# A change to a kernel

A Trainium2 kernel in Tile. Each change is traced through the code before it is run; then its result is given, and at the end why.

## The inputs

From the reference program:

~~~python
D_MODEL = 4096
BATCH = 1
SEQ = 256
DEPTH = 1
GRID_W = 64
CTX_LEN = 256
HEAD_DIM = 128
D_ATT = D_MODEL // 2
N_Q_HEADS = D_ATT // HEAD_DIM
N_KV_HEADS = N_Q_HEADS // 4
Q_PER_KV = N_Q_HEADS // N_KV_HEADS
D_KV = N_KV_HEADS * HEAD_DIM
D_LRU = D_MODEL // 2
LRU_BLOCKS = 16
LRU_BLOCK_DIM = D_LRU // LRU_BLOCKS
CONV_WIDTH = 4
CONV_PAD = (2, 1)
LRU_C = 8.0
ROPE_THETA = 10000.0
Q_BLOCK = 128
D_MIX = D_ATT + D_LRU
D_IN = D_ATT + 2 * D_KV + D_ATT + D_LRU + D_LRU
SPLITS = (D_ATT, D_ATT + D_KV, D_ATT + 2 * D_KV, 2 * D_ATT + 2 * D_KV, 2 * D_ATT + 2 * D_KV + D_LRU)
EPS = 1e-6
kernel_name = "hymba_rglru_gqa_dit_layer"
_drawn_inputs = setup_inputs
def setup_inputs(seed: int = 0) -> dict:
    key = jax.random.key(seed)
    ks = jax.random.split(key, 20)
    f32 = jnp.float32
    nrm = lambda k, shape, s: jax.random.normal(k, shape, f32) * s
    a0 = jax.random.uniform(ks[16], (DEPTH, 2, D_LRU), f32, 0.9, 0.999)
    a_base = a0 ** (1.0 / LRU_C)
    lam = jnp.log(a_base) - jnp.log1p(-a_base)
    return {
        "x": nrm(ks[0], (BATCH, SEQ, D_MODEL), 1.0),
        "c": nrm(ks[1], (BATCH, D_MODEL), 1.0),
        "ctx": nrm(ks[2], (BATCH, CTX_LEN, D_MODEL), 1.0),
        "c_ctx": nrm(ks[3], (D_MODEL,), 1.0),
        "w_ada": nrm(ks[4], (DEPTH, D_MODEL, 3 * D_MODEL), D_MODEL ** -0.5),
        "b_ada": nrm(ks[5], (DEPTH, 3 * D_MODEL), 0.01),
        "norm_w": 1.0 + nrm(ks[6], (DEPTH, D_MODEL), 0.01),
        "w_in": nrm(ks[7], (DEPTH, D_MODEL, D_IN), D_MODEL ** -0.5),
        "q_norm_w": 1.0 + nrm(ks[8], (DEPTH, HEAD_DIM), 0.01),
        "k_norm_w": 1.0 + nrm(ks[9], (DEPTH, HEAD_DIM), 0.01),
        "conv_w": nrm(ks[10], (DEPTH, CONV_WIDTH, D_LRU), CONV_WIDTH ** -0.5),
        "conv_b": nrm(ks[11], (DEPTH, D_LRU), 0.01),
        "lru_wa": nrm(ks[12], (DEPTH, 2, LRU_BLOCKS, LRU_BLOCK_DIM, LRU_BLOCK_DIM), LRU_BLOCK_DIM ** -0.5),
        "lru_ba": nrm(ks[13], (DEPTH, 2, D_LRU), 0.01),
        "lru_wx": nrm(ks[14], (DEPTH, 2, LRU_BLOCKS, LRU_BLOCK_DIM, LRU_BLOCK_DIM), LRU_BLOCK_DIM ** -0.5),
        "lru_bx": nrm(ks[15], (DEPTH, 2, D_LRU), 0.01),
        "lru_lambda": lam,
        "out_norm_att": 1.0 + nrm(ks[17], (DEPTH, D_ATT), 0.01),
        "out_norm_lru": 1.0 + nrm(ks[18], (DEPTH, D_LRU), 0.01),
        "w_out": nrm(ks[19], (DEPTH, D_MIX, D_MODEL), D_MIX ** -0.5),
    }
def setup_inputs(seed=0):
    import zlib
    import numpy as np
    out = dict(_drawn_inputs(seed))
    spreads = {}
    factors = {'b_ada': 4.221,
     'norm_w': 8.0,
     'q_norm_w': 8.0,
     'k_norm_w': 8.0,
     'conv_b': 8.0,
     'lru_ba': 64.0,
     'lru_bx': 64.0,
     'out_norm_att': 63.911,
     'out_norm_lru': 63.83}
    for name, (base, spread) in spreads.items():
        noise = np.random.default_rng([zlib.crc32(name.encode()), seed]).standard_normal(out[name].shape)
        drawn = base * np.exp(spread * noise) if base else spread * noise
        out[name] = __import__('jax').numpy.asarray(drawn.astype(out[name].dtype))
    for name, factor in factors.items():
        out[name] = (out[name] * factor).astype(out[name].dtype)
    return out
~~~

## The kernel

This version passes the check below. Parts that the changes do not touch are left out, as marked.

~~~python
import math
from contextlib import ExitStack
import concourse.bass as bass
import concourse.tile as tile
from concourse import mybir
from concourse._compat import with_exitstack
F32 = mybir.dt.float32
F32R = mybir.dt.float32r
AF = mybir.ActivationFunctionType
ALU = mybir.AluOpType
AX = mybir.AxisListType
D = 4096
SEQ = 256
CTX = 256
NT = SEQ + CTX
KT = D // 128
G = 4
NG = KT // G
HD = 128
NKV = 4
QPK = 4
NH = 16
D_ATT = 2048
D_KV = 512
D_LRU = 2048
NB = 16
EPS = 1e-6
C_Q, C_K, C_V, C_GA, C_XL, C_GL = 0, 2048, 2560, 3072, 5120, 7168
RAW = 6
MOD_V = 0
GATE_EVENTS = (28, 4, 4, 4, 4, 2, 2, 2, 2, 4, 4, 2, 0, 11, 11, 11, 11, 11, 11, 11, 5)
NCONST = 128 + 2 + 4 * 128
@with_exitstack
def kernel_body(
    ctx: ExitStack,
    tc: tile.TileContext,
    x: bass.AP,
    c: bass.AP,
    cx: bass.AP,
    c_ctx: bass.AP,
    w_ada: bass.AP,
    b_ada: bass.AP,
    norm_w: bass.AP,
# ... lines 44 to 54 left out
    out_norm_lru: bass.AP,
    w_out: bass.AP,
    consts: bass.AP,
    out: bass.AP,
):
    nc = tc.nc
    V, S, T = nc.vector, nc.scalar, nc.tensor
    cp = ctx.enter_context(tc.tile_pool(name="cp", bufs=1))
    h4 = ctx.enter_context(tc.tile_pool(name="h4", bufs=22))
    a8 = ctx.enter_context(tc.tile_pool(name="a8", bufs=6))
    rawp = ctx.enter_context(tc.tile_pool(name="rawp", bufs=RAW))
    hlp = ctx.enter_context(tc.tile_pool(name="hlp", bufs=6))
    lrp = ctx.enter_context(tc.tile_pool(name="lrp", bufs=4))
    t2p = ctx.enter_context(tc.tile_pool(name="t2p", bufs=4))
    gap = ctx.enter_context(tc.tile_pool(name="gap", bufs=1))
    smp = ctx.enter_context(tc.tile_pool(name="smp", bufs=2))
    drp = ctx.enter_context(tc.tile_pool(name="drp", bufs=1, space=bass.MemoryType.DRAM))
    psp = ctx.enter_context(tc.tile_pool(name="psp", bufs=8, space=bass.MemoryType.PSUM))
    ctx.enter_context(tc.manual_schedule())
    def h4t(shape, dt=F32):
        return h4.tile(shape, dt, tag="h4", name="h4t")
    def a8t(shape, dt=F32):
        return a8.tile(shape, dt, tag="a8", name="a8t")
    def t2t(shape, dt=F32):
        return t2p.tile(shape, dt, tag="t2", name="t2t")
    def lrt(shape, dt=F32):
        return lrp.tile(shape, dt, tag="lr", name="lrt")
    def bank():
        return psp.tile([128, 512], F32, tag="ps", name="ps")
    events = []
    def ev(fn, *loads):
        return (fn, loads)
    def play():
        loads = [l for _, ls in events for l in ls]
        tiles, nxt = [], 0
        for fn, ls in events:
            while nxt < len(loads) and len(tiles) < RAW:
                shape, src = loads[nxt]
                raw = rawp.tile(shape, F32, tag="raw", name="raw")
                nc.sync.dma_start(raw, src)
                tiles.append(raw)
                nxt += 1
            mine, tiles = tiles[: len(ls)], tiles[len(ls) :]
            fn(*mine)
    def skew(items, stages):
        out_ = []
        for t in range(len(items) + len(stages) - 1):
            def step(t=t):
                for s in reversed(range(len(stages))):
                    if 0 <= t - s < len(items):
                        stages[s](items[t - s])
            out_.append(ev(step))
        return out_
    def spread(steps, sides):
        total = sum(len(p) for _, p in steps)
        done = [0] * len(sides)
        at = 0
        for pre, pieces in steps:
            events.extend(pre)
            for p in pieces:
                events.append(p)
                at += 1
                for i, (lst, a, b) in enumerate(sides):
                    want = int(len(lst) * min(max((at / total - a) / (b - a), 0.0), 1.0) + 1e-6)
                    events.extend(lst[done[i] : want])
                    done[i] = max(want, done[i])
        for i, (lst, a, b) in enumerate(sides):
            events.extend(lst[done[i] :])
    con = cp.tile([128, 130], F32, name="con")
    ident = con[:, 0:128]
    sel = con[:, 128:130]
    epsc = cp.tile([128, 1], F32, name="epsc")
    ones_c = cp.tile([128, 1], F32, name="ones_c")
    par_t = lrt([128, 512])
    par = par_t[:, 0:384].rearrange("p (i n) -> p i n", i=3)
    cin = par_t[:, 384 : 384 + 2 * KT].rearrange("p (v k) -> p v k", v=2)
    nc.sync.dma_start(cin[:, 0, :], c[0].rearrange("(p k) -> p k", p=128))
    nc.sync.dma_start(cin[:, 1, :], c_ctx.rearrange("(p k) -> p k", p=128))
    sc32 = [lrt([128, KT // 2, 32]) for _ in range(2)]
    sc = cp.tile([128, 2, KT], F32, name="sc")
    tnh = smp.tile([128, 2, KT], F32, tag="cs", bufs=1, name="tnh")
    for i in range(2):
        V.memset(sc32[i], 0.0)
    V.memset(epsc, EPS)
    V.memset(ones_c, 1.0)
    V.memset(par, 0.0)
    S.activation(tnh, cin, AF.Tanh, scale=0.5)
    V.scalar_tensor_tensor(out=tnh, in0=tnh, scalar=1.0, in1=cin, op0=ALU.add, op1=ALU.mult)
    V.tensor_scalar_mul(sc, tnh, 0.5)
    for i in range(2):
        for v in range(2):
            V.tensor_copy(sc32[i][:, :, v], sc[:, v, KT // 2 * i : KT // 2 * i + KT // 2])
    root = cp.tile([128, 1], F32, name="root")
    S.activation(root, epsc, AF.Sqrt)
    parT = cp.tile([128, 3, 128], F32, name="parT")
# ... lines 150 to 155 left out
    lp = cp.tile([128, 2, 32], F32, name="lp")
    rope = cp.tile([128, 2, 2, 128], F32, name="rope")
    gT = cp.tile([128, KT], F32, name="gT")
    st = cp.tile([128, 4, NG], F32, name="st")
    rs = cp.tile([128, 4], F32, name="rs")
    xg, cg = [], []
    def load_stream(dst, src):
        for g in range(NG):
            a = h4t([128, 2, 512])
            nc.sync.dma_start(a, src[0, :, 512 * g : 512 * g + 512].rearrange("(t p) d -> p t d", p=128))
            dst.append(a)
    def load_first_params():
        nc.sync.dma_start(con, consts[:, 0:130])
        nc.sync.dma_start(par[0:96, 0, :], b_ada[0].rearrange("(j p) -> j p", p=128))
        nc.sync.dma_start(par[96:128, 0, :], norm_w[0].rearrange("(j p) -> j p", p=128))
    def load_params():
        nc.sync.dma_start(par[0:16, 1, :], out_norm_att[0].rearrange("(j p) -> j p", p=128))
        nc.sync.dma_start(par[16:32, 1, :], out_norm_lru[0].rearrange("(j p) -> j p", p=128))
        nc.sync.dma_start(par[32:48, 1, :], conv_b[0].rearrange("(j p) -> j p", p=128))
        nc.sync.dma_start(par[48:112, 1, :], conv_w[0].rearrange("k (j p) -> (k j) p", p=128))
        nc.sync.dma_start(par[112:113, 1, :], k_norm_w)
        nc.sync.dma_start(par[0:32, 2, :], lru_ba[0].rearrange("d (j p) -> (d j) p", p=128))
        nc.sync.dma_start(par[32:64, 2, :], lru_bx[0].rearrange("d (j p) -> (d j) p", p=128))
        nc.sync.dma_start(par[64:96, 2, :], lru_lambda[0].rearrange("d (j p) -> (d j) p", p=128))
    def row_stat(s, tiles, g):
        for t in range(2):
            j = t2t([128, 512])
            S.activation(j, tiles[g][:, t], AF.Square, accum_out=st[:, 2 * s + t, g : g + 1])
    def row_rstd(s):
        r = rs[:, 2 * s : 2 * s + 2]
        V.reduce_sum(out=r, in_=st[:, 2 * s : 2 * s + 2], axis=AX.X)
        S.activation(r, r, AF.Sqrt, bias=epsc, scale=1.0 / D)
        V.reciprocal(out=r, in_=r)
    def params(*rows):
        pp = bank()
        for i in rows:
            T.transpose(pp[:, 128 * i : 128 * i + 128], par[:, i, :], ident)
        V.tensor_copy(parT[:, rows[0] : rows[-1] + 1], pp[:, 128 * rows[0] : 128 * rows[-1] + 128].rearrange("p (i n) -> p i n", n=128))
        if rows[0] == 0:
            V.tensor_scalar_add(b_sc, b_sc, 1.0)
        else:
            V.tensor_scalar_mul(parT[:, 2, 0:64], parT[:, 2, 0:64], 0.5)
            V.tensor_scalar_mul(parT[:, 1, 0:32], parT[:, 1, 0:32], 0.5)
    def decay():
        tl = smp.tile([128, 4, 32], F32, tag="cs", bufs=1, name="tl")
# ... lines 201 to 206 left out
        V.tensor_tensor(out=tl[:, 2], in0=tl[:, 1], in1=tl[:, 1], op=ALU.mult)
        V.memset(tl[:, 3], 1.0 / 17.0)
        for k in (15, 13, 11, 9, 7, 5, 3, 1):
            V.tensor_tensor(out=tl[:, 3], in0=tl[:, 3], in1=tl[:, 2], op=ALU.mult)
            V.tensor_scalar_add(tl[:, 3], tl[:, 3], 1.0 / k)
        V.tensor_tensor(out=tl[:, 3], in0=tl[:, 3], in1=tl[:, 1], op=ALU.mult)
        V.tensor_scalar(out=tl[:, 0], in0=tl[:, 0], scalar1=0.0, scalar2=4.0, op0=ALU.max, op1=ALU.mult)
        V.scalar_tensor_tensor(out=lp[:, 0], in0=tl[:, 3], scalar=8.0, in1=tl[:, 0], op0=ALU.mult, op1=ALU.add)
        V.tensor_scalar_mul(lp[:, 1], lp[:, 0], -1.0)
    def rope_events(w):
        tabs = []
        def load():
            tab = lrt([128, 2, 2, 128])
            nc.sync.dma_start(tab.rearrange("p t f d -> p (t f d)"), consts[:, 130:642])
            tabs.append(tab)
            for t in range(2):
                nc.sync.dma_start(rope[:, t, 0], w.to_broadcast([128, 128]))
                rv = rope[:, t, 1].rearrange("p (a h f) -> p a h f", a=2, h=2)
                wv = w.rearrange("o (a h f) -> o a h f", a=2, h=2)
                for a in range(2):
                    for h in range(2):
                        nc.sync.dma_start(rv[:, a, h], wv[:, a, 1 - h].to_broadcast([128, 32]))
        def mul():
            V.tensor_tensor(out=rope, in0=rope, in1=tabs[0], op=ALU.mult)
        return [ev(load), ev(mul)]
    def mod_events(k0, nk, out_):
        n = 128 * nk
        step = 1024 // n
        quads = KT // 4
        evs = []
        for part, col0 in enumerate((128 * k0, D + 128 * k0)):
            on_v = MOD_V if part == 1 and nk == G else 0
            v_quads = [(quads * (2 * i + 1)) // (2 * on_v) for i in range(on_v)]
            p_quads = [q for q in range(quads) if q not in v_quads]
            src = w_ada[0, :, col0 : col0 + n].rearrange("(p k) n -> p k n", p=128)
            d = {}
            def on_vector(w, k, first, d=d, step=step, n=n):
                if first:
                    d["acc"] = [lrt([128, n]) for _ in range(2)]
                for v in range(2):
                    a = d["acc"][v]
                    for i in range(step):
                        s_ = sc[:, v, k + i : k + i + 1]
                        if first and i == 0:
                            V.tensor_scalar_mul(a, w[:, i], s_)
                        else:
                            V.scalar_tensor_tensor(out=a, in0=w[:, i], scalar=s_, in1=a, op0=ALU.mult, op1=ALU.add)
            def on_tensor(*ws, k, d=d, step=step, n=n, p_quads=p_quads):
                if k == 4 * p_quads[0]:
                    d["ps"] = bank()[:, 0:n]
                for i in range(step * len(ws)):
                    quad, q = divmod(k + i, 4)
                    T.matmul(
                        d["ps"][32 * q : 32 * q + 32, :],
                        sc32[(k + i) // (KT // 2)][:, (k + i) % (KT // 2)],
                        ws[i // step][:, i % step],
                        start=quad == p_quads[0],
# ... lines 264 to 266 left out
            k = 0
            while k < KT:
                quad = k // 4
                if quad in v_quads:
                    for kk in range(k, k + 4, step):
                        evs.append(ev(lambda w, kk=kk, f=on_vector, first=kk == 4 * v_quads[0]: f(w, kk, first),
                                      ([128, step, n], src[:, kk : kk + step])))
                    k += 4
                else:
                    m = max(4, step)
                    evs.append(ev(lambda *ws, k=k, f=on_tensor: f(*ws, k=k),
                                  *(([128, step, n], src[:, kk : kk + step]) for kk in range(k, k + m, step))))
                    k += m
            def row(d=d, n=n):
                r = t2t([128, n])
                S.copy(r, d["ps"])
                out_.append((r, d.get("acc")))
            if part == 0:
                evs.append(row)
            else:
                evs.append(row)
        return [e if isinstance(e, tuple) else ev(e) for e in evs]
    hx, hc = [None] * NG, [None] * NG
    abs_ = {}
    def coeff_events(k0, nk, rows):
        d = {}
        def sums():
            po = d["po"] = bank()
            for i, (row, acc) in enumerate(rows):
                for j in range(nk):
                    o, b = 8 * i + 2 * j, slice(128 * j, 128 * j + 128)
                    T.matmul(po[:, o : o + 2], row[:, b], sel, start=True, stop=acc is None, skip_group_check=True)
                    if acc is not None:
                        for v in range(2):
                            T.matmul(po[:, o + v : o + v + 1], acc[v][:, b], ones_c, start=False, stop=v == 1, skip_group_check=True)
        def fin():
            pv = d["po"][:, 0:16].rearrange("p (i j v) -> p i j v", i=2, v=2)[:, :, 0:nk]
            ab = smp.tile([128, 2, G, 2], F32, tag="ab", name="ab")[:, :, 0:nk]
            js = slice(k0, k0 + nk)
            V.tensor_tensor(out=ab[:, 0], in0=pv[:, 0], in1=b_sh[:, js].unsqueeze(2).to_broadcast([128, nk, 2]), op=ALU.add)
            V.tensor_tensor(out=ab[:, 1], in0=pv[:, 1], in1=b_sc[:, js].unsqueeze(2).to_broadcast([128, nk, 2]), op=ALU.add)
            V.tensor_tensor(out=ab[:, 1], in0=ab[:, 1], in1=nw[:, js].unsqueeze(2).to_broadcast([128, nk, 2]), op=ALU.mult)
            abs_[k0] = ab
        return [ev(sums), ev(fin)]
    def scale_rows(k0, nk, ss=(0, 1)):
        g, b = k0 // G, slice(128 * (k0 % G), 128 * (k0 % G + nk))
        for s in ss:
            xs = (xg, cg)[s][g]
            for t in range(2):
                S.activation(xs[:, t, b], xs[:, t, b], AF.Copy, scale=rs[:, 2 * s + t : 2 * s + t + 1])
    def prep_events(k0, nk, ss=(0, 1)):
        d = {}
        def turn(i):
            g, k = divmod(k0 + i, G)
            for s in ss:
                hh_ = (hx, hc)[s]
                if hh_[g] is None:
                    hh_[g] = [h4t([128, G, 256], F32R) for _ in range(2)]
            pt = d["pt", i] = bank()
            for s in ss:
                for t in range(2):
                    j = 2 * s + t
                    T.transpose(pt[:, 128 * j : 128 * j + 128], (xg, cg)[s][g][:, t, 128 * k : 128 * k + 128], ident)
        def modulate(i):
            g, k = divmod(k0 + i, G)
            ht = d["ht", i] = t2t([128, 2, 256])
            pt = d["pt", i]
            for s in ss:
                f = dict(scale=abs_[k0][:, 1, i, s : s + 1], bias=abs_[k0][:, 0, i, s : s + 1])
                S.activation(ht[:, s], pt[:, 256 * s : 256 * s + 256], AF.Identity, **f)
                S.activation((hx, hc)[s][g][0][:, k], pt[:, 256 * s : 256 * s + 256], AF.Identity, **f)
        def rest(i):
            g, k = divmod(k0 + i, G)
            for s in ss:
                hh = (hx, hc)[s][g]
                V.tensor_tensor(out=hh[1][:, k], in0=d["ht", i][:, s], in1=hh[0][:, k].bitcast(F32), op=ALU.subtract)
        return [ev(lambda: scale_rows(k0, nk, ss))] + skew(list(range(nk)), [turn, modulate, rest])
    units = []
    def unit(w_l, k0, kw, c0, cw):
        units.append(dict(load=([128, kw, cw], w_l[128 * k0 : 128 * (k0 + kw), c0 : c0 + cw].rearrange("(k p) n -> p k n", p=128))))
        return len(units) - 1
    def conv(u):
        if u >= len(units):
            return []
        shape, _ = units[u]["load"]
        def split(raw):
            hi = hlp.tile(shape, F32R, tag="hl", name="whi")
            lo = hlp.tile(shape, F32R, tag="hl", name="wlo")
            S.copy(hi, raw)
            V.tensor_tensor(out=lo, in0=raw, in1=hi.bitcast(F32), op=ALU.subtract)
            units[u]["hl"] = (hi, lo)
        return [ev(split, units[u]["load"])]
    def W(u, k, c, n):
        return tuple(p[:, k, c : c + n] for p in units[u]["hl"])
    accs = {}
    def acc_tile(name):
        if name not in accs:
            accs[name] = a8t([128, 4, 512])
        return accs[name]
    def accum(a, ps, k0):
        if k0 == 0:
            V.tensor_copy(a, ps)
        else:
            V.tensor_tensor(out=a, in0=ps, in1=a, op=ALU.add)
    pending = []
    def flush():
        for f in pending:
            f()
        pending.clear()
    def piece(mms, done=None):
        def go():
            mms()
            flush()
            if done is not None:
                pending.append(done)
        return ev(go)
    def kv_pieces(u, k0, nk, cw, c0, s, parts):
        hh_ = (hx, hc)[s]
        out_ = []
# ... lines 386 to 401 left out
            def done(d=d, name=name, cb=cb):
                accum(acc_tile(name)[:, 2 * s : 2 * s + 2, cb : cb + 256], d["ps"].rearrange("p (t n) -> p t n", t=2), k0)
# ... lines 404 to 406 left out
                def both(mms=mms):
                    mms(0)
                    mms(1)
# ... lines 410 to 412 left out
        out_ = []
        for pr in pairs:
            d = {}
            def mms(i0, i1, d=d, pr=pr):
                if i0 == 0:
                    d["ps"] = bank()
                for i in range(i0, i1):
                    g, k = divmod(k0 + i, G)
                    for z in range(3):
                        for j, (cc, b, s) in enumerate(pr):
                            hi, lo = (p[:, k] for p in (hx, hc)[s][g])
                            wh, wl = W(u, i, cc, 128)
                            a, b_ = ((wh, hi), (wh, lo), (wl, hi))[z]
                            f, e = i == 0 and z == 0 and j == 0, i == nk - 1 and z == 2 and j == 1
                            T.matmul(d["ps"][:, 256 * j : 256 * j + 256], a, b_, start=f, stop=e, skip_group_check=True)
            def done(d=d, pr=pr):
                b, s = pr[0][1:]
                a = acc_tile(f"l{b // 4}")
                if pr[0][2] != pr[1][2]:
                    accum(a[:, b % 4], d["ps"], k0)
                else:
                    accum(a[:, b % 4 : b % 4 + 2, 256 * s : 256 * s + 256], d["ps"].rearrange("p (b t) -> p b t", b=2), k0)
# ... lines 435 to 441 left out
    for k0, nk in groups:
# ... lines 443 to 446 left out
        )
    def group_steps(gi, ss):
        k0, nk = groups[gi]
        cw = 1024 // nk
# ... lines 451 to 465 left out
    def with_conv(steps, ahead=2):
        return [(conv(u + ahead), pieces) for u, pieces in steps]
# ... lines 468 to 471 left out
    def first_loads():
        load_first_params()
        load_stream(xg, x)
    events.append(ev(load_first_params))
    events.extend(first[:2])
    events.append(ev(lambda: load_stream(xg, x)))
    events.extend(first[2:5])
    events.append(ev(lambda: (load_stream(cg, cx), load_params())))
    events.extend(first[5:])
    events.append(ev(lambda: params(0)))
    events.extend(rows_ev)
    events.extend(coeff_events(*groups[0], rows0))
    for g in range(NG):
        events.append(ev(lambda g=g: row_stat(0, xg, g)))
    events.append(ev(lambda: row_rstd(0)))
    events.extend(prep_events(*groups[0], (0,)))
    for u in range(3):
        events.extend(conv(u))
    spread([([], p) for _, p in group_steps(0, (0,))], [([ev(lambda g=g: row_stat(1, cg, g)) for g in range(NG)], 0.0, 1.0)])
    events.append(ev(flush))
    events.append(ev(lambda: row_rstd(1)))
    events.extend(prep_events(*groups[0], (1,)))
    gate_q = []
    for gi, gr in enumerate(groups):
        sides = []
        if gi + 1 < len(groups):
            nxt = groups[gi + 1]
            rows = []
# ... lines 500 to 502 left out
        if gi == 1:
            sides.append(([ev(lambda: (params(1, 2), decay()))] + rope_events(k_norm_w), 0.2, 1.0))
        if gi == len(groups) - 1:
            sides.append((gate_q, 0.0, 1.0))
        if gi == 0:
            st0 = group_steps(0, (1,))
            spread([([], st0[0][1]), (conv(3), st0[1][1]), (conv(4), st0[2][1])], sides)
        elif gi == len(groups) - 1:
            last_group = (group_steps(gi, (0, 1)), sides)
        else:
            spread(with_conv(group_steps(gi, (0, 1))), sides)
    def gate_events(j):
        d = {}
        src = w_ada[0, :, 2 * D + 512 * j : 2 * D + 512 * j + 512].rearrange("(p k) n -> p k n", p=128)
        def mul(w, k):
            if k == 0:
                d["acc"] = gap.tile([128, 512], F32, tag="ga", name="gacc")
            for i in range(2):
                s_ = sc[:, 0, k + i : k + i + 1]
                if k + i == 0:
                    V.tensor_scalar_mul(d["acc"], w[:, i], s_)
                else:
                    V.scalar_tensor_tensor(out=d["acc"], in0=w[:, i], scalar=s_, in1=d["acc"], op0=ALU.mult, op1=ALU.add)
        def sums():
            d["pg"] = bank()
            for i in range(4):
                T.matmul(d["pg"][:, i : i + 1], d["acc"][:, 128 * i : 128 * i + 128], ones_c, start=True, stop=True)
        def fin():
            V.tensor_tensor(out=gT[:, 4 * j : 4 * j + 4], in0=d["pg"][:, 0:4], in1=b_ga[:, 4 * j : 4 * j + 4], op=ALU.add)
        return [ev(lambda w, k=k: mul(w, k), ([128, 2, 512], src[:, k : k + 2])) for k in range(0, KT, 2)] + [ev(sums), ev(fin)]
    gate_all = [e for j in range(8) for e in gate_events(j)]
    gate_at = [0]
    def gate_some(i):
        a = gate_at[0]
        gate_at[0] = a + GATE_EVENTS[i]
        return gate_all[a : gate_at[0]]
    gate_q.extend(gate_some(0))
    q_units = [[[unit(w_in[0], G * g + 2 * h, 2, C_Q + 512 * j, 512) for h in range(2)] for g in range(NG)] for j in range(4)]
    def gate_units(c0):
        return [[[unit(w_in[0], G * g, G, c0 + 512 * j + 256 * h, 256) for h in range(2)] for g in range(NG)] for j in range(4)]
    ga_units, gl_units = gate_units(C_GA), gate_units(C_GL)
    o_units = [[[unit(w_out[0], G * g + 2 * h, 2, 512 * j, 512) for h in range(2)] for g in range(NG)] for j in range(8)]
    spread(with_conv(last_group[0]), last_group[1])
    xl_d = drp.tile([4, 128, 4, 512], F32, name="xl_d")
    def spill():
        for i in range(4):
            nc.sync.dma_start(xl_d[i], accs[f"l{i}"])
            accs[f"l{i}"] = None
    def rows_steps(us, left, done):
        ps = []
        steps = []
        for g in range(NG):
            for h in range(2):
                u = us[g][h]
                def mms(t, u=u, g=g, h=h):
                    if g == 0 and h == 0:
                        ps.append(bank())
                    tk = slice(128 * t, 128 * t + 128)
                    for i in range(2):
                        hi, lo = (p[:, 2 * h + i, tk] for p in left[g])
                        wh, wl = W(u, i, 0, 512)
                        f, e = g == 0 and h == 0 and i == 0, g == NG - 1 and h == 1 and i == 1
                        T.matmul(ps[t], hi, wh, start=f, stop=False)
                        T.matmul(ps[t], hi, wl, start=False, stop=False)
                        T.matmul(ps[t], lo, wh, start=False, stop=e)
                end = g == NG - 1 and h == 1
                steps.append([u, [
                    piece(lambda mms=mms: mms(0), (lambda: done(0, ps)) if end else None),
                    piece(lambda mms=mms: mms(1), (lambda: done(1, ps)) if end else None),
                ]])
        return steps
    def cols_steps(us, done):
        ps = []
        steps = []
        for g in range(NG):
            for h in range(2):
                u = us[g][h]
                def mms(m, u=u, g=g, h=h):
                    if g == 0 and m == 0:
                        ps.append(bank())
                    o = ps[h][:, 256 * m : 256 * m + 256]
                    for k in range(G):
                        hi, lo = (p[:, k] for p in hx[g])
                        wh, wl = W(u, k, 128 * m, 128)
                        f, e = g == 0 and k == 0 and m == 0, g == NG - 1 and k == G - 1 and m == 1
                        T.matmul(o, wh, hi, start=f, stop=False, skip_group_check=True)
                        T.matmul(o, wh, lo, start=False, stop=False, skip_group_check=True)
                        T.matmul(o, wl, hi, start=False, stop=e, skip_group_check=True)
                end = g == NG - 1
                steps.append([u, [
                    piece(lambda mms=mms: mms(0)),
                    piece(lambda mms=mms: mms(1), (lambda h=h: done(h, ps[h])) if end else None),
                ]])
        return steps
    def norm_cols(ss):
        S.activation(ss, ss, AF.Sqrt, bias=epsc, scale=1.0 / HD)
        V.reciprocal(out=ss, in_=ss)
    def sum_squares(src, ss):
        for n in range(4):
            j = t2t([128, 128])
            S.activation(j, src[:, n], AF.Square, accum_out=ss[:, n : n + 1])
    def scale_heads(src, ss, dst):
        V.tensor_tensor(out=dst, in0=src, in1=ss.unsqueeze(2).to_broadcast([128, 4, 128]), op=ALU.mult)
    def rotate(a, t):
        o = t2t([128, 4, 128])
        av = a.rearrange("p n (a h f) -> p n a h f", a=2, h=2)
        ov = o.rearrange("p n (a h f) -> p n a h f", a=2, h=2)
        sv = rope[:, t, 1].rearrange("p (a h f) -> p a h f", a=2, h=2)
        for ax in range(2):
            for h in range(2):
                V.tensor_tensor(
                    out=ov[:, :, ax, h], in0=av[:, :, ax, 1 - h],
                    in1=sv[:, ax, h].unsqueeze(1).to_broadcast([128, 4, 32]), op=ALU.mult,
                )
        V.tensor_tensor(out=a, in0=a, in1=rope[:, t, 0].unsqueeze(1).to_broadcast([128, 4, 128]), op=ALU.mult)
        V.tensor_tensor(out=a, in0=a, in1=o, op=ALU.add)
    res = {}
    def key_events():
        d = {}
        def kv(t):
            return accs["k"][:, t].rearrange("p (n d) -> p n d", n=4)
        def start():
            d["ss"] = smp.tile([128, 4, 4], F32, tag="ss", name="ss")
            for t in range(4):
                sum_squares(kv(t), d["ss"][:, t])
        def norm():
            norm_cols(d["ss"])
        def mul(t):
            scale_heads(kv(t), d["ss"][:, t], kv(t))
            if t < 2:
                rotate(kv(t), t)
        def turn(t):
            d["pt", t] = bank()
            for n in range(4):
                T.transpose(d["pt", t][:, 128 * n : 128 * n + 128], kv(t)[:, n], ident)
        def put(t):
            if t == 0:
                res["kT"] = a8t([128, 4, 512])
            dst = res["kT"][:, :, 128 * t : 128 * t + 128]
            src = d["pt", t].rearrange("p (n k) -> p n k", n=4)
            if t < 2:
                S.copy(dst, src)
            else:
                S.activation(dst, src, AF.Copy, scale=kwc)
        return [ev(start), ev(norm)] + skew([0, 1, 2, 3], [mul, turn, put])
    att = [None, None]
    scale = HD ** -0.5
    def q_head_events(j, ps):
        d = {}
        def pv(t):
            return ps[t].rearrange("p (n d) -> p n d", n=4)
        def start():
            d["ss"] = smp.tile([128, 4, 4], F32, tag="ss", name="ss")
            for t in range(2):
                sum_squares(pv(t), d["ss"][:, t])
        def norm():
            norm_cols(d["ss"][:, 0:2])
        def mul():
            d["aa"] = [t2t([128, 4, 128]) for _ in range(2)]
            for t in range(2):
                scale_heads(pv(t), d["ss"][:, t], d["aa"][t])
        def turn(t):
            d["pt", t] = bank()
            for n in range(4):
                T.transpose(d["pt", t][:, 128 * n : 128 * n + 128], d["aa"][t][:, n], ident)
        def put(t):
            if t == 0:
                res["qT"] = h4t([128, 4, 256])
            S.copy(res["qT"][:, :, 128 * t : 128 * t + 128], d["pt", t].rearrange("p (n k) -> p n k", n=4))
        return [ev(start), ev(norm), ev(mul)] + skew([0, 1], [lambda t: rotate(d["aa"][t], t), turn, put])
    def attend_events(kv):
        d = {}
        def scores(it):
            b, h = it
            if it == (0, 0) and kv % 2 == 0:
                att[kv // 2] = a8t([128, 8, 256])
            d["sc", it] = bank()
            T.matmul(d["sc", it], res["qT"][:, h, 128 * b : 128 * b + 128], res["kT"][:, kv], start=True, stop=True)
        def softmax(it):
            mx = d["mx", it] = smp.tile([128, 2], F32, tag="mx", bufs=3, name="mx")
            V.reduce_max(out=mx[:, 0:1], in_=d["sc", it], axis=AX.X)
            V.tensor_scalar_mul(mx[:, 0:1], mx[:, 0:1], -scale)
            p = d["p", it] = t2t([128, 512])
            S.activation(p, d["sc", it], AF.Exp, bias=mx[:, 0:1], scale=scale, accum_out=mx[:, 1:2])
        def weigh(it):
            mx = d["mx", it]
            V.reciprocal(out=mx[:, 1:2], in_=mx[:, 1:2])
            V.tensor_scalar_mul(d["p", it], d["p", it], mx[:, 1:2])
        def turn(it):
            pt = d["pt", it] = bank()
            for k in range(4):
                T.transpose(pt[:, 128 * k : 128 * k + 128], d["p", it][:, 128 * k : 128 * k + 128], ident)
        def put(it):
            b, h = it
            if h % 2 == 0:
                d["pT", b, h // 2] = h4t([128, 4, 2, 128])
            S.copy(d["pT", b, h // 2][:, :, h % 2], d["pt", it].rearrange("p (k q) -> p k q", k=4))
        def values(it):
            b, h = it
            if h % 2 == 0:
                return
            i = h // 2
            if i == 0:
                d["po", b] = bank()
            for k in range(4):
                T.matmul(
                    d["po", b][:, 256 * i : 256 * i + 256], accs["v"][:, k, 128 * kv : 128 * kv + 128],
                    d["pT", b, i][:, k].rearrange("p h q -> p (h q)"), start=i == 0 and k == 0, stop=i == 1 and k == 3,
                    skip_group_check=True,
                )
        def keep(it):
            b, h = it
            if h != 3:
                return
            po = d["po", b].rearrange("p (h q) -> p h q", h=4)
            S.copy(att[kv // 2][:, 4 * (kv % 2) : 4 * (kv % 2) + 4, 128 * b : 128 * b + 128], po)
            sm = post[:, 1024 + 512 * b : 1024 + 512 * b + 512]
            if kv == 0:
                S.activation(sm, d["po", b], AF.Square)
            else:
                d["sq", b] = t2t([128, 512])
                S.activation(d["sq", b], d["po", b], AF.Square)
        def gather(it):
            b, h = it
            if h == 3 and kv > 0:
                sm = post[:, 1024 + 512 * b : 1024 + 512 * b + 512]
                V.tensor_tensor(out=sm, in0=sm, in1=d["sq", b], op=ALU.add)
        return skew([(b, h) for b in range(2) for h in range(4)], [scores, softmax, weigh, turn, put, values, keep, gather])
    def rstd_att_events():
        d = {}
        def sums():
            d["ps"] = bank()
            for b in range(2):
                for h in range(4):
                    T.matmul(
                        d["ps"][:, 128 * b : 128 * b + 128], ones, post[:, 1024 + 512 * b + 128 * h : 1024 + 512 * b + 128 * h + 128],
                        start=b == 0 and h == 0, stop=b == 1 and h == 3, skip_group_check=True,
                    )
        return [ev(sums), ev(lambda: rstd(d["ps"][:, 0:256], D_ATT, r_att))]
    def rstd(ps, n, r):
        S.activation(r, ps, AF.Sqrt, bias=epsc, scale=1.0 / n)
        V.reciprocal(out=r, in_=r)
    lru = [None, None]
    lw = {}
    def lru_load(n):
        if n >= NB:
            return
        wg = lrt([128, 2, 2, 128])
        for z, wz in enumerate((lru_wa, lru_wx)):
            nc.sync.dma_start(wg[:, :, z], wz[0, :, n].rearrange("d i j -> i d j"))
        xin = lrt([128, 2, 256])
        nc.sync.dma_start(xin, xl_d[n // 4, :, n % 4].rearrange("p (s t) -> p s t", s=2))
        lw[n] = wg, xin
    def lru_events(n):
        d = {}
        nn = slice(n, n + 1)
        def conv1():
            if n % 8 == 0:
                lru[n // 8] = a8t([128, 8, 256])
            wg, xin = lw[n]
            u = d["u"] = lrt([128, 2, 256])
            S.activation(u, xin, AF.Identity, scale=cvw[2][:, nn], bias=cvb[:, nn])
            for k, (a, b) in ((1, (slice(1, 256), slice(0, 255))), (0, (slice(2, 256), slice(0, 254))), (3, (slice(0, 255), slice(1, 256)))):
                V.scalar_tensor_tensor(out=u[:, :, a], in0=xin[:, :, b], scalar=cvw[k][:, nn], in1=u[:, :, a], op0=ALU.mult, op1=ALU.add)
        def uf():
            return d["u"].rearrange("p s t -> p (s t)")
        def gate(r, z):
            d["g", z] = bank()
            T.matmul(d["g", z], lw[n][0][:, r, z], uf(), start=True, stop=True)
        def q(r):
            return slice(16 * r + n, 16 * r + n + 1)
        def tha(r):
            S.activation(d["TH"][:, r], d["g", 0], AF.Tanh, scale=0.5, bias=hba[:, q(r)])
        def thx(r):
            S.activation(d["TI"][:, r], d["g", 1], AF.Tanh, scale=0.5, bias=hbx[:, q(r)])
            S.activation(d["A"][:, r], d["TH"][:, r], AF.Exp, scale=lp[:, 1, q(r)], bias=lp[:, 1, q(r)])
            S.activation(d["TH"][:, r], d["TH"][:, r], AF.Tanh, scale=lp[:, 0, q(r)], bias=lp[:, 0, q(r)])
        def square(r):
            d["sq"] = t2t([128, 512])
            S.activation(d["sq"], d["A"][:, r], AF.Square)
        def gain(r):
            V.scalar_tensor_tensor(out=d["TH"][:, r], in0=d["sq"], scalar=1.0, in1=d["TH"][:, r], op0=ALU.add, op1=ALU.mult)
        def s2():
            gate(0, 0)
        def s3():
            d["A"], d["TH"], d["TI"] = (h4t([128, 2, 512]) for _ in range(3))
            tha(0)
            gate(0, 1)
        def s4():
            thx(0)
            gate(1, 0)
        def s5():
            lru_load(n + 1)
            square(0)
            tha(1)
            gate(1, 1)
        def s6():
            gain(0)
            thx(1)
            square(1)
        def s7():
            gain(1)
            V.scalar_tensor_tensor(
                out=d["TI"], in0=d["TI"], scalar=1.0, in1=uf().unsqueeze(1).to_broadcast([128, 2, 512]), op0=ALU.add, op1=ALU.mult
            )
        def s8():
            S.activation(d["TH"], d["TH"], AF.Sqrt, scale=0.25)
        def s9():
            V.tensor_tensor(out=d["TI"], in0=d["TI"], in1=d["TH"], op=ALU.mult)
        def s10():
            A, B, H = d["A"], d["TI"], d["TH"]
            for r in range(2):
                cs, xs = ((slice(256, 512), slice(0, 256)), (slice(511, 255, -1), slice(255, None, -1)))[r]
                last = slice(511, 512) if r == 0 else slice(256, 257)
                V.tensor_tensor_scan(out=H[:, r, cs], data0=A[:, r, cs], data1=B[:, r, cs], initial=0.0, op0=ALU.mult, op1=ALU.add)
                V.tensor_tensor_scan(out=H[:, r, xs], data0=A[:, r, xs], data1=B[:, r, xs], initial=H[:, r, last], op0=ALU.mult, op1=ALU.add)
        def s11():
            o = lru[n // 8][:, n % 8]
            V.tensor_tensor(out=o, in0=d["TH"][:, 0, 0:256], in1=d["TH"][:, 1, 0:256], op=ALU.add)
            if n == 0:
                S.activation(sm_l, o, AF.Square)
            else:
                d["sq"] = t2t([128, 256])
                S.activation(d["sq"], o, AF.Square)
        def s12():
            if n:
                V.tensor_tensor(out=sm_l, in0=sm_l, in1=d["sq"], op=ALU.add)
        return [ev(f) for f in (conv1, s2, s3, s4, s5, s6, s7, s8, s9, s10, s11, s12)]
    def rstd_lru_events():
        d = {}
        def sums():
            d["ps"] = bank()
            T.matmul(d["ps"][:, 0:256], ones, sm_l, start=True, stop=True)
        return [ev(sums), ev(lambda: rstd(d["ps"][:, 0:256], D_LRU, r_lru))]
    def gate_done(j, dst, onw):
        def done(h, ps):
            for m in range(2):
                o = ps[:, 256 * m : 256 * m + 256]
                sg = t2t([128, 256])
                n = 4 * j + 2 * h + m
                S.activation(sg, o, AF.Tanh, scale=0.5)
                V.scalar_tensor_tensor(out=sg, in0=sg, scalar=1.0, in1=o, op0=ALU.add, op1=ALU.mult)
                a = dst[n // 8][:, n % 8]
                V.scalar_tensor_tensor(out=a, in0=a, scalar=onw[:, n : n + 1], in1=sg, op0=ALU.mult, op1=ALU.mult)
        return done
    mh = [None] * 8
    def mixed_events(r):
        def src():
            return (att + lru)[r // 2][:, 4 * (r % 2) : 4 * (r % 2) + 4]
        def mul():
            rb = (r_att if r < 4 else r_lru).unsqueeze(1).to_broadcast([128, 4, 256])
            V.tensor_tensor(out=src(), in0=src(), in1=rb, op=ALU.mult)
        def high():
            mh[r] = h4t([128, 4, 256], F32R), h4t([128, 4, 256], F32R)
            S.copy(mh[r][0], src())
        def low():
            V.tensor_tensor(out=mh[r][1], in0=src(), in1=mh[r][0].bitcast(F32), op=ALU.subtract)
        return [ev(mul), ev(high), ev(low)]
    post_t = []
    class Post:
        def __getitem__(self, i):
            return post_t[0][i]
    post = Post()
    def make_post():
        post_t.append(a8t([128, 2048]))
        V.memset(ones, 1.0)
    class Late:
        pass
    def start_post():
        nonlocal ones, r_att, r_lru, sm_l
        t = a8t([128, 2048])
        post_t.append(t)
        ones, r_att, r_lru, sm_l = t[:, 0:128], t[:, 128:384], t[:, 384:640], t[:, 640:896]
        V.memset(ones, 1.0)
    ones = r_att = r_lru = sm_l = None
    lru_all = [e for n in range(NB) for e in lru_events(n)]
    n_lru = len(lru_all)
    cuts = [n_lru * i // 9 for i in range(10)]
    def lru_some(i):
        return lru_all[cuts[i] : cuts[i + 1]]
    q_ps = []
    att_side = []
    for j in range(4):
        hold = []
        sides = [(gate_some(1 + j), 0.0, 1.0)]
        if j == 0:
            sides.append(([ev(spill)] + key_events() + [ev(start_post)] + rope_events(q_norm_w) + [ev(lambda: lru_load(0))], 0.05, 0.9))
        else:
            sides.append((att_side, 0.0, 1.0))
            sides.append((lru_some(j - 1), 0.0, 1.0))
        def q_done(t, ps, hold=hold):
            if t == 0:
                hold.extend(ps)
        spread(with_conv(rows_steps(q_units[j], hx, q_done)), sides)
        class Ps:
            def __init__(self, h):
                self.h = h
            def __getitem__(self, t):
                return self.h[t]
# ... lines 902 to 920 left out
    def out_events(j, d):
        def load():
            d["xr"] = a8t([128, 2, 512])
            nc.sync.dma_start(d["xr"], x[0, :, 512 * j : 512 * j + 512].rearrange("(t p) d -> p t d", p=128))
        def turn():
            d["pg"] = bank()
            for i in range(4):
                n = 4 * j + i
                T.matmul(d["pg"][:, 128 * i : 128 * i + 128], gT[:, n : n + 1].to_broadcast([128, 128]), ident, start=True, stop=True)
        def put():
            d["gb"] = t2t([128, 512])
            S.copy(d["gb"], d["pg"])
        return [ev(load), ev(turn), ev(put)]
    for j in range(8):
        d = {}
        def o_done(t, ps, j=j, d=d):
            o = t2t([128, 512])
            V.tensor_tensor(out=o, in0=ps[t], in1=d["gb"], op=ALU.mult)
            V.tensor_tensor(out=d["xr"][:, t], in0=d["xr"][:, t], in1=o, op=ALU.add)
            stores.append(lambda: nc.sync.dma_start(out[0, 128 * t : 128 * t + 128, 512 * j : 512 * j + 512], d["xr"][:, t]))
# ... lines 941 to 944 left out
        def store():
            for f in stores:
                f()
            stores.clear()
# ... lines 949 to 953 left out
_INS = ["x", "c", "ctx", "c_ctx", "w_ada", "b_ada", "norm_w", "w_in", "q_norm_w", "k_norm_w", "conv_w", "conv_b",
        "lru_wa", "lru_ba", "lru_wx", "lru_bx", "lru_lambda", "out_norm_att", "out_norm_lru", "w_out"]
_OUTS = [((1, 256, 4096), "float32")]
# ... lines 957 to 969 left out
    tab = np.stack([full_c.reshape(2, 128, 128), full_s.reshape(2, 128, 128)], axis=1)
    con[:, 130:642] = tab.transpose(2, 0, 1, 3).reshape(128, 512)
    return con
def kernel(**inputs):
# ... lines 974 to 980 left out
    for name in _INS + ["shape_consts"]:
        a = _np.ascontiguousarray(inputs[name] if name in inputs else _shape_constants())
        arrays[f"in_{name}_dram"] = a
        args.append(nc.dram_tensor(f"in_{name}_dram", a.shape, _mybir.dt.from_np(a.dtype), kind="ExternalInput").ap())
    for i, (shape, dtype) in enumerate(_OUTS):
        dt = _mybir.dt.from_np(_np.dtype(dtype))
        args.append(nc.dram_tensor(f"out_{i}_dram", shape, dt, kind="ExternalOutput").ap())
# ... lines 988 to 993 left out
~~~

## The check

Each version is built for the chip and then run in the instruction-level simulator with its race detector on. The run must end, and the outputs must be finite and agree with the reference within bounds. A version can fail by a data race, a semaphore race, a deadlock, NaN or inf, wrong values, a read of memory that it has not written, or a refusal by the build. The simulator fills memory that was never written with NaN and refuses most reads of bytes that still belong to an earlier tile. Tile gives a tile its slot at its first write; tiles of one tag take their slots in the order in which the code first writes them, while other ready work may be reordered; a deadlock over slots is found when the kernel is built.

## Change 1, to the kernel above

~~~diff
--- before.py
+++ after.py
@@ -28,7 +28,7 @@
 C_Q, C_K, C_V, C_GA, C_XL, C_GL = 0, 2048, 2560, 3072, 5120, 7168
 RAW = 6
 MOD_V = 0
-GATE_EVENTS = (28, 4, 4, 4, 4, 2, 2, 2, 2, 4, 4, 2, 0, 11, 11, 11, 11, 11, 11, 11, 5)
+GATE_EVENTS = (28, 4, 4, 4, 4, 2, 2, 2, 2, 4, 4, 2, 0, 12, 12, 12, 12, 12, 12, 12, 6)
 NCONST = 128 + 2 + 4 * 128
 @with_exitstack
 def kernel_body(
@@ -64,7 +64,7 @@
     a8 = ctx.enter_context(tc.tile_pool(name="a8", bufs=6))
     rawp = ctx.enter_context(tc.tile_pool(name="rawp", bufs=RAW))
     hlp = ctx.enter_context(tc.tile_pool(name="hlp", bufs=6))
-    lrp = ctx.enter_context(tc.tile_pool(name="lrp", bufs=4))
+    lrp = ctx.enter_context(tc.tile_pool(name="lrp", bufs=1))
     t2p = ctx.enter_context(tc.tile_pool(name="t2p", bufs=4))
     gap = ctx.enter_context(tc.tile_pool(name="gap", bufs=1))
     smp = ctx.enter_context(tc.tile_pool(name="smp", bufs=2))
@@ -77,8 +77,8 @@
         return a8.tile(shape, dt, tag="a8", name="a8t")
     def t2t(shape, dt=F32):
         return t2p.tile(shape, dt, tag="t2", name="t2t")
-    def lrt(shape, dt=F32):
-        return lrp.tile(shape, dt, tag="lr", name="lrt")
+    def lrt(shape, tag):
+        return lrp.tile(shape, F32, tag=tag, name="lr_" + tag, bufs=2 if tag == "wg" else 1)
     def bank():
         return psp.tile([128, 512], F32, tag="ps", name="ps")
     events = []
@@ -96,15 +96,19 @@
                 nxt += 1
             mine, tiles = tiles[: len(ls)], tiles[len(ls) :]
             fn(*mine)
-    def skew(items, stages):
+    def skew(items, stages, every=1, at=None):
+        at = at or list(range(len(stages)))
         out_ = []
-        for t in range(len(items) + len(stages) - 1):
+        for t in range(every * (len(items) - 1) + at[-1] + 1):
             def step(t=t):
-                for s in reversed(range(len(stages))):
-                    if 0 <= t - s < len(items):
-                        stages[s](items[t - s])
+                for f, a in reversed(list(zip(stages, at))):
+                    i, r = divmod(t - a, every)
+                    if r == 0 and 0 <= i < len(items):
+                        f(items[i])
             out_.append(ev(step))
         return out_
+    def idle(n):
+        return [ev(lambda: None) for _ in range(n)]
     def spread(steps, sides):
         total = sum(len(p) for _, p in steps)
         done = [0] * len(sides)
@@ -125,12 +129,12 @@
     sel = con[:, 128:130]
     epsc = cp.tile([128, 1], F32, name="epsc")
     ones_c = cp.tile([128, 1], F32, name="ones_c")
-    par_t = lrt([128, 512])
+    par_t = lrt([128, 512], "xin")
     par = par_t[:, 0:384].rearrange("p (i n) -> p i n", i=3)
     cin = par_t[:, 384 : 384 + 2 * KT].rearrange("p (v k) -> p v k", v=2)
     nc.sync.dma_start(cin[:, 0, :], c[0].rearrange("(p k) -> p k", p=128))
     nc.sync.dma_start(cin[:, 1, :], c_ctx.rearrange("(p k) -> p k", p=128))
-    sc32 = [lrt([128, KT // 2, 32]) for _ in range(2)]
+    sc32 = [lrt([128, KT // 2, 32], "wg") for _ in range(2)]
     sc = cp.tile([128, 2, KT], F32, name="sc")
     tnh = smp.tile([128, 2, KT], F32, tag="cs", bufs=1, name="tnh")
     for i in range(2):
@@ -216,7 +220,7 @@
     def rope_events(w):
         tabs = []
         def load():
-            tab = lrt([128, 2, 2, 128])
+            tab = lrt([128, 2, 2, 128], "u")
             nc.sync.dma_start(tab.rearrange("p t f d -> p (t f d)"), consts[:, 130:642])
             tabs.append(tab)
             for t in range(2):
@@ -242,7 +246,7 @@
             d = {}
             def on_vector(w, k, first, d=d, step=step, n=n):
                 if first:
-                    d["acc"] = [lrt([128, n]) for _ in range(2)]
+                    d["acc"] = [lrt([128, n], t) for t in ("xin", "u")]
                 for v in range(2):
                     a = d["acc"][v]
                     for i in range(step):
@@ -530,7 +534,10 @@
         def fin():
             V.tensor_tensor(out=gT[:, 4 * j : 4 * j + 4], in0=d["pg"][:, 0:4], in1=b_ga[:, 4 * j : 4 * j + 4], op=ALU.add)
         return [ev(lambda w, k=k: mul(w, k), ([128, 2, 512], src[:, k : k + 2])) for k in range(0, KT, 2)] + [ev(sums), ev(fin)]
-    gate_all = [e for j in range(8) for e in gate_events(j)]
+    gate_all = []
+    for j in range(8):
+        g_ = gate_events(j)
+        gate_all += g_[:16] + idle(1) + g_[16:]
     gate_at = [0]
     def gate_some(i):
         a = gate_at[0]
@@ -644,7 +651,7 @@
                 S.copy(dst, src)
             else:
                 S.activation(dst, src, AF.Copy, scale=kwc)
-        return [ev(start), ev(norm)] + skew([0, 1, 2, 3], [mul, turn, put])
+        return [ev(start), ev(norm)] + skew([0, 1, 2, 3], [mul, turn, put], every=3, at=[0, 2, 3])
     att = [None, None]
     scale = HD ** -0.5
     def q_head_events(j, ps):
@@ -657,19 +664,18 @@
                 sum_squares(pv(t), d["ss"][:, t])
         def norm():
             norm_cols(d["ss"][:, 0:2])
-        def mul():
-            d["aa"] = [t2t([128, 4, 128]) for _ in range(2)]
-            for t in range(2):
-                scale_heads(pv(t), d["ss"][:, t], d["aa"][t])
+        def mul(t):
+            d["aa", t] = t2t([128, 4, 128])
+            scale_heads(pv(t), d["ss"][:, t], d["aa", t])
         def turn(t):
             d["pt", t] = bank()
             for n in range(4):
-                T.transpose(d["pt", t][:, 128 * n : 128 * n + 128], d["aa"][t][:, n], ident)
+                T.transpose(d["pt", t][:, 128 * n : 128 * n + 128], d["aa", t][:, n], ident)
         def put(t):
             if t == 0:
                 res["qT"] = h4t([128, 4, 256])
             S.copy(res["qT"][:, :, 128 * t : 128 * t + 128], d["pt", t].rearrange("p (n k) -> p n k", n=4))
-        return [ev(start), ev(norm), ev(mul)] + skew([0, 1], [lambda t: rotate(d["aa"][t], t), turn, put])
+        return [ev(start), ev(norm)] + skew([0, 1], [mul, lambda t: rotate(d["aa", t], t), turn, put], at=[0, 1, 3, 4]) + idle(1)
     def attend_events(kv):
         d = {}
         def scores(it):
@@ -727,7 +733,7 @@
             if h == 3 and kv > 0:
                 sm = post[:, 1024 + 512 * b : 1024 + 512 * b + 512]
                 V.tensor_tensor(out=sm, in0=sm, in1=d["sq", b], op=ALU.add)
-        return skew([(b, h) for b in range(2) for h in range(4)], [scores, softmax, weigh, turn, put, values, keep, gather])
+        return skew([(b, h) for b in range(2) for h in range(4)], [scores, softmax, weigh, turn, put, values, keep, gather], every=2, at=[0, 1, 2, 4, 5, 6, 7, 8])
     def rstd_att_events():
         d = {}
         def sums():
@@ -747,10 +753,10 @@
     def lru_load(n):
         if n >= NB:
             return
-        wg = lrt([128, 2, 2, 128])
+        wg = lrt([128, 2, 2, 128], "wg")
         for z, wz in enumerate((lru_wa, lru_wx)):
             nc.sync.dma_start(wg[:, :, z], wz[0, :, n].rearrange("d i j -> i d j"))
-        xin = lrt([128, 2, 256])
+        xin = lrt([128, 2, 256], "xin")
         nc.sync.dma_start(xin, xl_d[n // 4, :, n % 4].rearrange("p (s t) -> p s t", s=2))
         lw[n] = wg, xin
     def lru_events(n):
@@ -760,7 +766,7 @@
             if n % 8 == 0:
                 lru[n // 8] = a8t([128, 8, 256])
             wg, xin = lw[n]
-            u = d["u"] = lrt([128, 2, 256])
+            u = d["u"] = lrt([128, 2, 256], "u")
             S.activation(u, xin, AF.Identity, scale=cvw[2][:, nn], bias=cvb[:, nn])
             for k, (a, b) in ((1, (slice(1, 256), slice(0, 255))), (0, (slice(2, 256), slice(0, 254))), (3, (slice(0, 255), slice(1, 256)))):
                 V.scalar_tensor_tensor(out=u[:, :, a], in0=xin[:, :, b], scalar=cvw[k][:, nn], in1=u[:, :, a], op0=ALU.mult, op1=ALU.add)
@@ -828,6 +834,15 @@
             if n:
                 V.tensor_tensor(out=sm_l, in0=sm_l, in1=d["sq"], op=ALU.add)
         return [ev(f) for f in (conv1, s2, s3, s4, s5, s6, s7, s8, s9, s10, s11, s12)]
+    def lru_order():
+        evs = [lru_events(n) for n in range(NB)]
+        out_ = [evs[0][0]] + idle(2)
+        for n in range(NB):
+            out_ += evs[n][1:8]
+            if n + 1 < NB:
+                out_ += [evs[n + 1][0]]
+            out_ += evs[n][8:]
+        return out_
     def rstd_lru_events():
         d = {}
         def sums():
@@ -875,7 +890,7 @@
         ones, r_att, r_lru, sm_l = t[:, 0:128], t[:, 128:384], t[:, 384:640], t[:, 640:896]
         V.memset(ones, 1.0)
     ones = r_att = r_lru = sm_l = None
-    lru_all = [e for n in range(NB) for e in lru_events(n)]
+    lru_all = lru_order()
     n_lru = len(lru_all)
     cuts = [n_lru * i // 9 for i in range(10)]
     def lru_some(i):
~~~

### Trace

**Step 1. The hunks in order.**
- `GATE_EVENTS`: seven 11s become 12s and the last 5 becomes 6.
- `lrp` goes to `bufs=1`. `lrt` takes a tag, with two slots for `"wg"` and one for any other.
- `skew` gains `every` and `at`; `idle(n)` is new.
- `par_t` takes `"xin"`, `sc32` `"wg"`, the rope table `"u"`, and `acc` `"xin"` and `"u"`.
- `gate_all` gains one idle event per block.
- `key_events`, `q_head_events` and `attend_events` get new stage times. `aa` is now made per `t`.
- `lru_load` and `conv1` use the tags `"wg"`, `"xin"` and `"u"`.
- `lru_order` replaces the plain list and moves `conv1` of n+1 between s8 and s9 of n.

**Step 2. Gate counts.** Do the constants cover the list? `gate_events` yields 16 muls, sums and fin, so 18; with the idle it is 19, times 8 is 152. The new sum is 28+16+8+4+4+2+0 = 62, plus 84, plus 6, which is 152. `g_[:16] + idle(1) + g_[16:]` loses nothing. The old sum was 62+77+5 = 144 = 8·18. Both match.

**Step 3. Is `gT` ready for the output turns?** The hidden lines hold the calls for entries 13 to 20. If one entry goes with each output block j, the events done before block j number 62+12j, against a need of 19(j+1). For j=0 that is 62 against 19, for j=3 98 against 76, for j=5 122 against 114, for j=6 134 against 133, and for j=7 146 against 152. Before, j=7 had 139 against 144, so its last events also fell inside that block. What remains there is three muls, idle, sums, fin instead of three muls, sums, fin. `spread` plays the last event of a side at that side's end fraction for either length, so fin stays where it was.

**Step 4. `skew` arithmetic.** With the defaults, the step count is (len(items)−1)+(len(stages)−1)+1, the old value. `divmod(t - a, every)` gives a negative i for t < a, which `0 <= i` rejects. Keys: 3·3+3+1 = 13 steps; mul at 3i, turn at 3i+2, put at 3i+3. At step 3, put(0) runs before mul(1), because the stages are reversed. Last: mul(3) at 9, turn at 11, put at 12, inside the range. Attention: 2·7+8+1 = 23 steps; the gather of item 7 is at 22. No stage is dropped.

**Step 5. Query heads.** Who writes `d["aa", t]` before it is read? At t=0 mul(0); at t=1 rotate(0) then mul(1); at t=2 rotate(1); at t=3 turn(0); at t=4 put(0) then turn(1); at t=5 put(1). Each reader follows its writer, and `qT` is allocated at put(0). The t2 tiles live at t=2 are aa0, aa1 and rotate's `o`, three of four; one LRU square makes four.

**Step 6. Attention order and t2 slots.** p(i) is made at 2i+1, scaled at 2i+2 and transposed at 2i+4. p(i+1) comes at 2i+3 and p(i+2) at 2i+5, after the turn, so two are live. `keep` makes `sq` at step 13 for item 3: p4 left at 12, p5 is live, then `sq`, then p6. That is three, plus one LRU square: four. At 14 the gather and turn(5) free two. The LRU's squares do not overlap, since gain(0) precedes square(1) in s6, and s11's is read in s12. Could `sg` of `gate_done` be a fifth? For cols steps, `done` runs at the end of a block or in the first piece of the next one. If the last attention sits in that block, its final turn is at step 18 of 22, so no p is left by the last events. The list placing is partly hidden; what is printed needs no more than four.

**Step 7. PSUM banks.** Does the stretching hold more? sc lives from 2i to 2i+1, pt from 2i+4 to 2i+5, po from step 8 to 13 and then 16 to 21: three banks at once. The running product has two, an LRU gate one (tha reads bank 0 before the next `gate`), and the gate sum one: seven of eight. In the head phase the old product's two replace sc and po, and mul(1) at t=1 ends them before turn(0) at t=3.

**Step 8. Tag `"wg"`.** The two slots first hold `sc32[0]` and `sc32[1]`, each [128,16,32], 2048 bytes a partition, the size of `wg` [128,2,2,128]. Their readers are the `on_tensor` matmuls (partly left out), all among the modulation events, before the q blocks. `lru_load(0)` comes in q block 0 and `lru_load(1)` in s5 of n=0. `lru_load(n+1)` in s5 of n needs the slot of n−1, whose last reader is `gate(1, 1)` in s5 of n−1. `s5` calls the load before its own `gate(1, 1)`, but that reads wg n, in the other slot. Closed for n=0, 7 and 14; at n=15 the load returns.

**Step 9. Tag `"xin"`, one slot.** `par_t` is last read by `params(1, 2)` in group 1 and `cin` much earlier. xin(0) follows in q block 0. xin(n+1) is loaded in s5 of n, after all reads of xin(n) in `conv1` of n. Every wait points to earlier program order, so the sync queue cannot close a cycle. `MOD_V = 0` keeps `acc` unused.

**Step 10. Tag `"u"`, one slot.** The key rope table ends with its mul, then the query table, then u(0) in q block 1. u(n+1) is written in `conv1` of n+1, between s8 and s9 of n. The last read of u(n) is `uf()` in s7. `evs[n][1:8]` is s2 to s8, so s7 comes first. `conv1` of n+1 also follows its load in s5. This holds for n=0, 7 and 14; for n=15 `conv1` is skipped.

**Step 11. Does moving `conv1` of 8 clash with `lru[0]` or the a8 slots?** It sets `lru[1]`; s11 of 7 still indexes `lru[7 // 8]`, slot 0. The length is 3+16·11+15 = 194, with cuts 0, 21, 43, 64, 86, 107 and on to 194. `conv1` of 8 sits at 3+84+7 = 94, in part 4; it was 96 of 192, part 4 from 85. Live a8 tiles then are post, two att, `lru[0]` and `lru[1]`, plus `v` and `kT` until the fourth attention ends. That end lies in a hidden block, and the part has not changed.

**Step 12. h4 slots.** s3 of n+1 still follows s12 of n, so A, TH and TI are three. hx takes 16, qT one. pT(0) is made at step 5 and read by step 8; the next is at 9, so one. That is 21 of 22.

**Step 13. Ends of LRU blocks.** s12 of n is at 12n+14 against 12n+11. The gates read two blocks at a time, at block ends or in the first piece of the next block, so three events do not cross a printed reader.

**Step 14. Weighing.** No step leaves a fault. The riskiest access is u(n+1) written into the single `"u"` slot; `evs[n][1:8]` before `evs[n + 1][0]` closes it. Some doubt stays over the hidden placing of sides. The forecast is a pass.

Verdict before the run: it passes the check (chance of passing: 87 in 100).

### Result

The version passed the check.

## Why change 1 passed

A near version deadlocked:

~~~text
DeadlockException: Deadlock detected!
Tile gacc_8833 (needed by I-8834, InstTensorScalarPtr from kernel.py::527) is waiting for a slot of tag 'ga' of pool 'gap' (bufs=1); all of that tag's slots are held by gacc_7696.
Tile raw_8836 (needed by I-8837, InstDMACopy from kernel.py::94) is waiting for a slot of tag 'raw' (without tag= or offset=, a tile's tag is its name) of pool 'rawp' (bufs=6); all of that tag's slots are held by raw_8650, raw_8675, raw_8689, raw_8727, raw_8771, raw_8806.
If the tiles on a line above must be live at the same time, raise bufs= for their tag or give some of them another tag.
  line 1006, in kernel: with _tile.TileContext(nc) as tc:
~~~

From that version to this one:

~~~diff
--- before.py
+++ after.py
@@ -29,5 +29,5 @@
 RAW = 6
 MOD_V = 0
-GATE_EVENTS = (28, 4, 4, 4, 4, 2, 2, 2, 2, 4, 4, 2, 0, 11, 11, 11, 11, 11, 11, 11, 5)
+GATE_EVENTS = (28, 4, 4, 4, 4, 2, 2, 2, 2, 4, 4, 2, 0, 12, 12, 12, 12, 12, 12, 12, 6)
 NCONST = 128 + 2 + 4 * 128
 @with_exitstack
@@ -536,10 +536,7 @@
         return [ev(lambda w, k=k: mul(w, k), ([128, 2, 512], src[:, k : k + 2])) for k in range(0, KT, 2)] + [ev(sums), ev(fin)]
     gate_all = []
-    late = []
     for j in range(8):
         g_ = gate_events(j)
-        gate_all += g_[:1] + late[:1] + g_[1:2] + late[1:] + g_[2:16]
-        late = g_[16:]
-    gate_all += late
+        gate_all += g_[:16] + idle(1) + g_[16:]
     gate_at = [0]
     def gate_some(i):
~~~

`gap` has `bufs=1`, so the next block's first mul takes the slot only after the last reader of the old `gacc`. In this version `gate_all += g_[:16] + idle(1) + g_[16:]` keeps a block whole: 16 muls, one idle event, `sums`, `fin`, then the next block. `sums` is the last reader of `d["acc"]`, so the new `gacc` waits only on work written earlier.

The near version wrote `g_[:1] + late[:1] + g_[1:2] + late[1:] + g_[2:16]`. There the first mul of block j, which allocates and first writes `gacc`, stood before the `sums` of block j−1. The message names this pair: `gacc_8833`, needed by I-8834, waits while `gacc_7696` holds the only slot. The full `raw` tag is likely a consequence, its tiles waiting on work queued behind that mul. The deciding rule comes from the message and the stated slot rule: a tile gets its slot at its first write, and a one-slot tag must be freed by work that does not itself wait behind that write.

The re-tagged one-slot buffers obey the same order. `u` of n+1 is written in `conv1` after s8 of n, past its last read in s7; `xin` of n+1 is loaded in s5, after `conv1` of n.

On a chip. No chip run of this version is shown, and a pass in the simulator leaves that open.

The trace in hindsight. The forecast was right. Step 2 counted the gate events, 152 against 152, but no step tested the order over the one slot of `ga`, which is what the near version broke; the mul–sums order was left unchecked. Steps 8 to 10 did close the re-tagged buffers.

Step 13 is false at the end: "s12 of n is at 12n+14" holds for n up to 14. For n=15 no `conv1` follows, so s12 is at 193, two later than the old 191.

Steps 3, 6, 11 and 13 rested partly on left-out placing of the sides; step 11 left seven a8 tiles against six slots to a hidden block. The pass settles those doubts for the simulator.

To carry over. When events are reordered or interleaved around a one-slot tag, check that the last reader of the old tile is written before the first write of the new one, as well as that the event counts match.
